# A change to a kernel

A Trainium2 kernel in raw Bass. Each change is traced through the code before it is run; then its result is given, and at the end why.

## The inputs

From the reference program:

~~~python
D_MODEL = 1024
BATCH = 1
SEQ = 256
DEPTH = 2
GRID_W = 64
CTX_LEN = 256
N_MOD = 9
D_FF = 2816
RMS_EPS = 1e-6
NEG_INF = -1e30
ROPE_THETA = 10000.0
N_MIX_GROUPS = 4
GROUP_W = D_MODEL // N_MIX_GROUPS
MIX_W = N_MIX_GROUPS * GROUP_W
MLA_HEADS = 4
MLA_NOPE = 64
MLA_ROPE = 32
MLA_V = GROUP_W // MLA_HEADS
MLA_Q_LORA = 256
MLA_KV_LORA = 128
MLA_QBLK = 128
NAT_HEADS = 4
NAT_HD = GROUP_W // NAT_HEADS
NAT_KR = 8
NAT_KC = 16
GDN_HEADS = 4
GDN_DK = 64
GDN_DV = GROUP_W // GDN_HEADS
GDN_CHUNK = 64
SSM_HEADS = 4
SSM_P = GROUP_W // SSM_HEADS
SSM_GROUPS = 2
SSM_STATE = 128
SSM_CHUNK = 128
CONV_K = 5
MLA_COLS = MLA_Q_LORA + MLA_KV_LORA + MLA_ROPE
NAT_COLS = 3 * GROUP_W
GDN_QK = GDN_HEADS * GDN_DK
GDN_QKV = 2 * GDN_QK + GDN_HEADS * GDN_DV
GDN_COLS = GDN_QKV + GROUP_W + 4 * GDN_HEADS
SSM_XBC = GROUP_W + 2 * SSM_GROUPS * SSM_STATE
SSM_COLS = GROUP_W + SSM_XBC + 2 * SSM_HEADS
IN_COLS = MLA_COLS + NAT_COLS + GDN_COLS + SSM_COLS
~~~

The reference program's inputs, by name, type and shape:

~~~text
x: float32 [1, 256, 1024]
c: float32 [1, 1024]
ctx: float32 [1, 256, 1024]
c_ctx: float32 [1024]
w_mod: float32 [2, 1024, 9216]
b_mod: float32 [2, 9216]
norm_g: float32 [2, 6, 1024]
ffn1_w1: float32 [2, 1024, 2816]
ffn1_w3: float32 [2, 1024, 2816]
ffn1_w2: float32 [2, 2816, 1024]
ffn2_w1: float32 [2, 1024, 2816]
ffn2_w3: float32 [2, 1024, 2816]
ffn2_w2: float32 [2, 2816, 1024]
w_in: float32 [2, 1024, 3256]
w_out: float32 [2, 1024, 1024]
mla_gq: float32 [2, 256]
mla_gkv: float32 [2, 128]
mla_wuq: float32 [2, 256, 384]
mla_wukv: float32 [2, 128, 512]
mla_gout: float32 [2, 256]
nat_rpb: float32 [2, 4, 15, 31]
nat_gout: float32 [2, 256]
gdn_conv_w: float32 [2, 5, 768]
gdn_a_log: float32 [2, 2, 4]
gdn_dt_bias: float32 [2, 2, 4]
gdn_gnorm: float32 [2, 64]
ssm_conv_w: float32 [2, 5, 768]
ssm_conv_b: float32 [2, 768]
ssm_a_log: float32 [2, 2, 4]
ssm_dt_bias: float32 [2, 2, 4]
ssm_d: float32 [2, 4]
ssm_gnorm: float32 [2, 256]
~~~

## The kernel

This version passes the check below. Parts that the changes do not touch are left out, as marked.

~~~python
from contextlib import ExitStack
import numpy as np
import concourse.bass as bass
from concourse import mybir
F32 = mybir.dt.float32
F32R = mybir.dt.float32r
ALU = mybir.AluOpType
ACT = mybir.ActivationFunctionType
AX = mybir.AxisListType.X
P = 128
RING = 4
SLOT = 8 * 272
EPS = 1e-6
NEG = -1e30
LEVELS = (5, 6)
C_IDENT, C_ONES, C_TRI, C_NEG, C_HALF, C_NATM = 0, 128, 256, 512, 768, 896
C_COS, C_SIN, C_ROT, C_PAIR, C_LEV = 960, 1216, 1472, 1504, 1536
C_FLIP = C_LEV + 2 * len(LEVELS) * P
C_DIR = C_FLIP + P
C_SEL = C_DIR + 2
C_TILE = C_SEL + 2
C_SPREAD = C_TILE + 4
C_END = C_SPREAD + 2 * P
def constants(grid_w, window, theta, rope, lat):
# ... lines 25 to 40 left out
    first = np.clip(q - window // 2, 0, grid_w - window)
# ... lines 42 to 66 left out
def trunk(nc, out, consts, x, c, ctx, c_ctx, w_mod, b_mod, norm_g, ffn1_w1, ffn1_w3, ffn1_w2,
# ... lines 68 to 70 left out
    LAYERS, D, _ = w_in.shape
    KC = D // P
    FF = ffn1_w1.shape[2]
    FB = FF // P
    LAT, CTX = x.shape[1], ctx.shape[1]
    T = LAT + CTX
    HALF = CTX
# ... lines 78 to 80 left out
    ROWS, RW = 4, 64
    NT = T // P
    MLA_SCALE, NAT_SCALE, GDN_SCALE = 96 ** -0.5, 64 ** -0.5, 64 ** -0.5
    PARTS = 2
    HB = FB // PARTS
    MOD_PIECES = NMOD * D // 256
    IN_PIECES = [[(1184, 256)], [(1440, 256)], [(1696, 256)], [(1952, 272)], [(2224, 256), (3248, 8)],
                 [(2480, 256)], [(2736, 256)], [(2992, 256)], [(0, 256)], [(256, 160)], [(416, 256)],
                 [(672, 256)], [(928, 256)]]
# ... lines 90 to 96 stand in the diff
    MOD_AFTER = {("up0", 0, 0): ("ffn0", 0), ("up1", 0, 0): ("ffn1", 0)}
    GAP_BEFORE = {("in", 0): ("gap0", 0), ("up0", 0, 1): ("gap1", 0), ("up0", 1, 0): ("gap2", 0),
                  ("in", 1): ("gap0", 1)}
    for l in range(LAYERS):
        stages += [((name, l, 0), count, True) for name, count in FFN_PIECES]
# ... lines 102 to 104 left out
    PIECES, SPLIT, SPLIT_PIECE = {}, [], []
# ... lines 106 to 110 left out
    for name, count, is_split in stages:
        for j in range(count):
# ... lines 113 to 115 left out
            if name in GAP_BEFORE and j == 0:
                for _ in range(MOD_PLAN[GAP_BEFORE[name]]):
                    next_piece(GAP_BEFORE[name], False)
# ... lines 119 to 125 stand in the diff
        if place is None or not 1 <= j <= MOD_PLAN[place]:
            return None
        return MOD_FIRST[place] + j - 1
    es = ExitStack()
    with es:
        ARENA = 30336
# ... lines 132 to 135 left out
        uT = sb("uT", [P, KC, T])
        cst_at = -(-nc.sbuf_base // 32) * 32
        cst = sb("cst", [P, C_END])
        ident_r = nc.alloc_sbuf_tensor_at("ident_r", [P, P], F32R, offset=cst_at + 4 * C_HALF)
        negmask_r = nc.alloc_sbuf_tensor_at("negmask_r", [P, 2, P], F32R, offset=cst_at + 4 * C_NEG)
        xT = sb("xT", [P, KC, T])
        ring = sb("ring", [P, RING, SLOT])
        prm = sb("prm", [P, LAYERS, 196])
        gpar = sb("gpar", [P, LAYERS, 36])
# ... lines 145 to 147 left out
        scT = sb("scT", [P, 2 * KC + 32])
# ... lines 149 to 155 left out
        ps = [es.enter_context(nc.psum_tensor(f"bank{b}", [P, 512], F32)) for b in range(8)]
        sems = {}
        def sem(name):
            if name not in sems:
                sems[name] = es.enter_context(nc.semaphore(name))
            return sems[name]
        ident = cst[:, C_IDENT:C_IDENT + P]
# ... lines 163 to 166 left out
        def view(at, *shape, parts=slice(0, P)):
            n = int(np.prod(shape))
            v = arena[parts, at:at + n]
            if len(shape) == 1:
                return v
            names = "abcd"[:len(shape)]
            return v.rearrange(f"p ({' '.join(names)}) -> p {' '.join(names)}",
                               **{k: s for k, s in zip(names, shape)})
        def rounded(name, at, *shape):
            return nc.alloc_sbuf_tensor_at(name, [P, *shape], F32R, offset=arena_at + 4 * at)
        uh, ul = rounded("uh", 0, KC, T), rounded("ul", 4096, KC, T)
        wh, wl = rounded("wh", 8192, 2, 2048), rounded("wl", 12288, 2, 2048)
        hh, hl = rounded("hh", 16384, HB, T), rounded("hl", 22016, HB, T)
        uTh, ul_in = rounded("uTh", ARENA, KC, T), rounded("ul_in", 15488, KC, T)
        wh_in, wl_in = rounded("wh_in", 19584, 2, SLOT), rounded("wl_in", 23936, 2, SLOT)
        sq = view(16384, KC, T)
        silu_t = view(27648, 2, T)
        sq_in, u_in = view(8192, KC, T), view(0, KC, T)
# ... lines 185 to 198 left out
        CIN = 4
# ... lines 200 to 233 left out
        tmp_s = view(27744, 2, 256)
        sc_s = uT[:, 4:6, :]
        xdt = uT[:, 6, :].rearrange("p (d n) -> p d n", d=2)
# ... lines 237 to 247 stand in the diff
        met = sem("met")
        def meeting(eng):
            count = [0]
            def meet():
                count[0] += 1
                eng.drain().then_inc(met, 1)
                eng.wait_ge(met, 4 * count[0])
            return meet
        def linked(eng, s):
            count = [0]
            def link(ins):
                count[0] += 1
                ins.then_inc(s, 1)
                eng.wait_ge(s, count[0])
# ... lines 262 to 269 left out
        row_copied, row_turned, mod_copied = sem("row_copied"), sem("row_turned"), sem("mod_copied")
        head_in = sem("head_in")
        cond_turned, cond_ready = sem("cond_turned"), sem("cond_ready")
        params_in, mla_w_in, nat_bias_in = sem("params_in"), sem("mla_w_in"), sem("nat_bias_in")
        setup_t, setup_copied = sem("setup_t"), sem("setup_copied")
        mod_ready = sem("mod_ready")
        x_ready, x_squared, x_scaled = sem("x_ready"), sem("x_squared"), sem("x_scaled")
        u_dve, u_act = sem("u_dve"), sem("u_act")
        sums_ready, rms_ready = sem("sums_ready"), sem("rms_ready")
# ... lines 279 to 283 left out
        UNITS = []
# ... lines 285 to 323 left out
        POST_BANK, PRE_BANK = 5, 4
# ... lines 325 to 330 left out
        def pre_halves(l, j):
            return halves(l, j == 2)
# ... lines 333 to 338 left out
        def wait_x(eng, q, m):
            if m in POOL_ADDS:
                eng.wait_ge(x_added, len(POOL_ADDS) * q + POOL_ADDS.index(m) + 1)
            else:
                eng.wait_ge(x_ready, (KC - len(POOL_ADDS)) * q + m + 1 - sum(a < m for a in POOL_ADDS))
# ... lines 344 to 355 left out
        def squares_of(j):
            return sq_in if j == 1 else sq
# ... lines 358 to 378 left out
        def _(sp):
            def piece(n, srcs):
                if n >= RING:
                    before = SPLIT[n - RING]
                    if before is None:
                        sp.wait_ge(mods_done, MOD_PIECE.index(n - RING) + 1)
                    else:
                        sp.wait_ge(wl_ready, before + 1)
                for dst, src in srcs:
                    sp.dma_start(dst, src).then_inc(weights_landed[n % RING], 16)
            def cols(n, k, w):
                return ring[:, n % RING, 0:k * w].rearrange("p (k w) -> p k w", k=k)
            def mod_piece(g):
                l, p = divmod(g, MOD_PIECES)
                n = MOD_PIECE[g]
                src = rows(w_mod[l])[:, :, p * 256:(p + 1) * 256]
                piece(n, [(cols(n, KC, 256)[:, h:h + 4, :], src[:, h:h + 4, :]) for h in (0, 4)])
            def mod_pieces(place, first=0, last=None):
                if place not in MOD_PLAN:
                    return
                for g in range(MOD_FIRST[place] + first, MOD_FIRST[place] + (last or MOD_PLAN[place])):
                    mod_piece(g)
            def up_srcs(w1, w3, part):
                def srcs(p, n):
                    dst = ring[:, n % RING, 0:2048].rearrange("p (w k n) -> p w k n", w=2, k=KC)
# ... lines 404 to 406 left out
            def down_srcs(w2, part):
                def srcs(p, n):
                    dst = cols(n, HB, P)
# ... lines 410 to 412 left out
            def ffn(l, f, w1, w3, w2):
                for part in range(PARTS):
                    up, down = up_srcs(rows(w1[l]), rows(w3[l]), part), down_srcs(rows(w2[l]), part)
                    for j, n in enumerate(PIECES[f"up{part}", l, f]):
                        piece(n, up(j, n))
                        if j == 0:
# ... lines 419 to 461 stand in the diff
                for j, ranges in enumerate(IN_PIECES):
                    n = PIECES["in", l][j]
                    dst = cols(n, KC, IN_WIDTH[j])
# ... lines 465 to 475 left out
                sp.dma_start(mlaw[:, 768:1280], mla_wukv[l]).then_inc(mla_w_in, 16)
                mod_pieces(("mix", l), last=RING)
                sp.wait_ge(pieces_done, SPLIT[PIECES["in", l][-1]] + 1)
                with nc.allow_non_contiguous_dma(reason="Toeplitz expansion of the window bias"):
                    for t in range(2):
                        for rq in range(2):
                            for h in range(NH):
                                at = ((l * NH + h) * 15 + 7 - (2 * t + rq)) * 31 + 15 - (RW - 1)
                                src = bass.AP(nat_rpb.tensor, at, [(1, RW), (31, ROWS), (1, RW)])
                                dst = natb[rq * RW:(rq + 1) * RW, t, h, :].rearrange("p (r k) -> p r k", r=ROWS)
                                sp.dma_start(dst, src).then_inc(nat_bias_in, 16)
                mod_pieces(("mix", l), first=RING)
                for j in range(OUT_PIECES):
                    n = PIECES["out", l][j]
                    dst = cols(n, KC, 256)
                    piece(n, [(dst[:, h:h + 4, :], wo[:, h:h + 4, j * 256:(j + 1) * 256]) for h in (0, 4)])
                ffn(l, 1, ffn2_w1, ffn2_w3, ffn2_w2)
            sp.wait_ge(sem("out_copied"), 4)
            sp.dma_start(out.rearrange("b (t p) n -> p (b t) n", p=P), view(0, 2, D)).then_inc(sem("stored"), 16)
            sp.wait_ge(sem("stored"), 16)
        @block.tensor
        def _(pe):
# ... lines 498 to 518 stand in the diff
                    turned = pe.matmul(bank[:, 256 + 2 * b:258 + 2 * b], mod_row[:, b * P:(b + 1) * P],
                                       cst[:, C_SEL:C_SEL + 2], start=True, stop=True)
# ... lines 521 to 532 stand in the diff
                def bank(g):
                    return ps[banks[(g - first) % len(banks)]]
                for g in range(first, last):
                    mod_product(g, bank(g), g if g == first else max(g - len(banks) + 1, first))
                    if g > first and len(banks) == 2:
                        mod_turn(g - 1, bank(g - 1))
                    if g == last - 1 or len(banks) == 1:
                        mod_turn(g, bank(g))
            def spread(n, bank, hs):
                pe.wait_ge(inverse_ready, n + 1)
                at = quadrants(hs)
                for i in tiles_of(hs):
                    last = pe.matmul(bank[:, i * P:(i + 1) * P],
                                     cst[at, C_TILE + i:C_TILE + i + 1].to_broadcast([P - at.start, P]),
                                     inverse[at, :], start=True, stop=True)
                last.then_inc(inverse_spread, 1)
            def token_sums(bank, squares, hs, first, last):
                for i in tiles_of(hs):
# ... lines 551 to 556 stand in the diff
                    pe.wait_ge(x_squared, 8 * (3 * l + j) + m + 1)
                    done = token_sums(ps[PRE_BANK], squares_of(j)[:, m, :], hs, m == 0, m == KC - 1)
                    if m == 2 and second[0] is not None:
                        mod_product(*second, second[0])
                    if m == 5 and second[0] is not None:
                        mod_turn(*second)
                done.then_inc(sums_ready, 1)
                if third[0] is not None:
                    mod_product(*third, third[0] - 1)
                spread(6 * l + 2 * j, ps[PRE_BANK], hs)
                if third[0] is not None:
                    mod_turn(*third)
            def postnorm(l, j, first):
# ... lines 570 to 576 left out
                token_sums(ps[POST_BANK], ysq_of(j), hs, False, True).then_inc(sums_ready, 1)
# ... lines 578 to 580 left out
            def gap(l, j):
                first, second, third = gap_mods(l, j)
# ... lines 583 to 590 left out
            def ffn(l, f, hs):
# ... lines 592 to 594 left out
                for part in range(PARTS):
                    g0 = FB * i + HB * part
                    for j, n in enumerate(PIECES[f"up{part}", l, f]):
                        b = SPLIT[n] % 2
                        pe.wait_ge(wl_ready, SPLIT[n] + 1)
# ... lines 600 to 603 left out
                        for g, k in order:
                            if fresh and g == 0:
                                wait_low(pe, l, 2 * f, k)
                            ws = slice((g * KC + k) * P, (g * KC + k + 1) * P)
                            last = split_product(ps[2 * (j % 2) + g][:, t0:T], (wh[:, b, ws], wl[:, b, ws]),
# ... lines 609 to 614 stand in the diff
                            mod_product(ffn_mod(l, f, part, j), ps[6], ffn_mod(l, f, part, j))
                    for j, n in enumerate(PIECES[f"down{part}", l, f]):
                        b = SPLIT[n] % 2
                        pe.wait_ge(wl_ready, SPLIT[n] + 1)
# ... lines 619 to 626 left out
            def proj(l):
                def product(n, k):
                    kind, j, c0, w, dest = UNITS[n]
# ... lines 630 to 641 left out
                pe.wait_ge(wl_ready, SPLIT[PIECES["in", l][0]] + 1)
# ... lines 643 to 649 left out
                for n in range(2, NU):
                    j = UNITS[n][1]
                    if j != UNITS[n - 1][1]:
                        pe.wait_ge(wl_ready, SPLIT[PIECES["in", l][j]] + 1)
# ... lines 654 to 926 left out
            def scan(l):
                for n in range(NT):
# ... lines 929 to 984 left out
                    pe.wait_ge(mod_copied, mods[1])
# ... lines 986 to 1024 left out
            def store():
                for m in range(KC):
                    wait_x(pe, 3 * LAYERS - 1, m)
                for t in range(2):
                    for i in range(2):
                        for m in range(4):
                            last = pe.transpose(ps[2 * t + i][:, m * P:(m + 1) * P],
                                                xT[:, 4 * i + m, CTX + t * P:CTX + (t + 1) * P], ident)
# ... lines 1033 to 1045 stand in the diff
                proj(l)
                meet()
                chunks(l)
# ... lines 1049 to 1058 left out
            store()
        @block.scalar
        def _(act):
# ... lines 1062 to 1080 stand in the diff
                    act.wait_ge(row_turned, g)
                A(mod_row[:, :], bank[:, 256:512], ACT.Copy).then_inc(row_copied, 1)
            def mod_column_out(g, bank):
                l, p = divmod(g, MOD_PIECES)
                act.wait_ge(row_turned, g + 1)
                A(modT[:, l, 2 * p:2 * p + 2, :], bank[:, 256:260].rearrange("p (b v) -> p b v", b=2),
                  ACT.Copy).then_inc(mod_copied, 1)
            def mod_work(first, last, banks=(6,)):
                def bank(g):
                    return ps[banks[(g - first) % len(banks)]]
                for g in range(first, last):
                    if g > first and len(banks) == 2:
                        mod_column_out(g - 1, bank(g - 1))
                    mod_row_out(g, bank(g))
                    if g == last - 1 or len(banks) == 1:
                        mod_column_out(g, bank(g))
            def round_piece(n, floats, high=wh):
                act.wait_ge(weights_landed[n % RING], 32 * (n // RING + 1))
                if SPLIT[n] >= 2:
                    act.wait_ge(pieces_done, SPLIT[n] - 1)
                A(high[:, SPLIT[n] % 2, 0:floats], ring[:, n % RING, 0:floats], ACT.Copy).then_inc(wh_ready, 1)
            def norm(n, bank, hs):
                act.wait_ge(sums_ready, n + 1)
                at = quadrants(hs)
                A(root[at, :], bank[at, 0:P], ACT.Sqrt, bias=epsc[at, 0:1], scale=1.0 / D).then_inc(rms_ready, 1)
# ... lines 1106 to 1114 left out
            def load_sqrt():
                A(small[:, 60:61], epsc[:, 0:1], ACT.Sqrt)
            def round_next(l, j):
# ... lines 1118 to 1120 left out
                if j2 == 1:
                    act.wait_ge(pieces_done, SPLIT[PIECES["down1", l, 0][-1]] + 1)
                    round_piece(PIECES["in", l2][0], KC * IN_WIDTH[0], wh_in)
                else:
                    round_piece(PIECES["up0", l2, j2 // 2][0], 2048)
            def prenorm(l, j, second=(None, None), third=(None, None)):
# ... lines 1127 to 1136 stand in the diff
                    if m == KC - 1 and second[0] is not None:
                        mod_column_out(*second)
# ... lines 1139 to 1144 stand in the diff
                        act.wait_ge(x_scaled, 8 * p + m + 1)
                        A(u[:, m, 0:CTX], u[:, m, 0:CTX], ACT.Identity, scale=gpre[:, j, m, 0:1],
                          bias=modT[:, l, 3 * j * KC + m, 0:1]).then_inc(u_act, 1)
                    act.wait_ge(u_dve, 8 * p + m + 1)
                    if 0 in hs:
                        act.wait_ge(u_act, 8 * p + m + 1)
                    A(high[:, m, t0:T], u[:, m, t0:T], ACT.Copy).then_inc(uh_ready, 1)
                    if m == 1 and third[0] is not None:
                        mod_column_out(*third)
            def gap(l, j):
                first, second, third = gap_mods(l, j)
# ... lines 1156 to 1165 left out
            def ffn(l, f, hs):
                t0 = HALF * hs[0]
                i = 2 * l + f
                for part in range(PARTS):
                    up, down = PIECES[f"up{part}", l, f], PIECES[f"down{part}", l, f]
                    g0 = FB * i + HB * part
                    for j in range(HB):
# ... lines 1173 to 1179 left out
                        act.wait_ge(gated, g0 + j + 1 + GATE_CREDIT)
                        A(hh[:, j, t0:T], silu_t[:, j % 2, t0:T], ACT.Copy).then_inc(hh_ready, 1)
                        if j and ffn_mod(l, f, part, j - 1) is not None:
# ... lines 1183 to 1188 stand in the diff
                        if j < KC - 1:
                            round_piece(down[j + 1], HB * P)
                        elif part + 1 < PARTS:
                            round_piece(PIECES[f"up{part + 1}", l, f][0], 2048)
# ... lines 1193 to 1196 left out
            def proj(l):
# ... lines 1198 to 1209 left out
                for n, (kind, j, c0, w, (to, b)) in enumerate(UNITS):
# ... lines 1211 to 1215 left out
                    if to == "cin":
# ... lines 1217 to 1219 left out
                        dst, src = cin[:, b % CIN, s0:2, 2:258], bank[:, :].rearrange("p (s n) -> p s n", s=2)[:, s0:2]
                    elif to == "krT":
                        dst, src = krT[64:96, :], bank[64:96, :]
                    elif to in ("cT", "nqkT"):
                        t0 = first_of(l, (to, b))
                        dst, src = {"cT": cT, "nqkT": nqkT}[to][:, b, t0:T], bank[:, t0:T]
                        scale = NAT_SCALE if to == "nqkT" and b < 2 else 1.0
                    else:
                        c1 = 256 if gates_only(l, (to, b)) else 0
                        dst = {"zgG": zgG, "zgS": zgS, "natv": natv}[to][:, b, c1:w]
                        src = bank[:, 0:w - c1]
                    A(dst, src, ACT.Copy, scale=scale).then_inc(proj_copied, 1)
# ... lines 1232 to 1382 left out
            def levels(l):
                def spread(dst, src, t):
                    for q in range(4):
                        o = slice(32 * q, 32 * q + 32)
                        at = src[o, :, :].rearrange("p x (d t h) -> p d t h x", d=2, t=NT)
                        last = A(dst.rearrange("p d (h n) -> p d h n", h=NH)[o, :, :, o], at[:, :, t], ACT.Copy)
                    return last
# ... lines 1390 to 1397 left out
                for t in range(NT):
                    w0 = (l * NT + t) * 2
                    for s in range(NLV):
                        c0 = w0 * NLV + 2 * s
                        for d in range(2):
                            act.wait_ge(sem("p1_ready"), c0 + d + 1)
                            A(P1[:, d, :], ps[2 + d][:, :], ACT.Copy).then_inc(sem("p1_copied"), 1)
# ... lines 1405 to 1429 left out
            def out_proj(l, hs):
                t0 = HALF * hs[0]
                for j in range(OUT_PIECES):
                    round_piece(PIECES["out", l][j], 2048)
                    if j == 0:
                        for m in range(KC):
                            A(uh[:, m, t0:T], uT[:, m, t0:T], ACT.Copy).then_inc(uh_ready, 1)
# ... lines 1437 to 1442 left out
            def store():
                for i in range(4):
                    act.wait_ge(sem("out_turned"), i + 1)
                    A(view(i * 512, 512), ps[i][:, :], ACT.Copy).then_inc(sem("out_copied"), 1)
            act.wait_ge(cond_turned, 1)
# ... lines 1448 to 1459 stand in the diff
                proj(l)
                meet()
                chunks(l)
# ... lines 1463 to 1473 left out
        def _(dve):
            meet = meeting(dve)
            link = linked(dve, sem("dve_link"))
            V = nc.vector
            TT, STT, TS = V.tensor_tensor, V.scalar_tensor_tensor, V.tensor_scalar
# ... lines 1479 to 1484 left out
            def setup():
                V.memset(epsc[:, 0:1], EPS)
                V.memset(epsc[:, 1:2], EPS * GDN_SCALE ** -2).then_inc(sem("const_set"), 1)
                for n in range(GATE_CREDIT):
                    V.memset(small[:, 52 + n:53 + n], 0.0).then_inc(gated, 1)
                    V.memset(small[:, 54 + n:55 + n], 0.0).then_inc(hl_ready, 1)
                for n in range(Y_CREDIT):
# ... lines 1492 to 1507 stand in the diff
                dve.wait_ge(mod_copied, MOD_PIECES * l + 12 * j + 8)
                both = modT[:, l, 3 * j * KC:(3 * j + 2) * KC, :]
                link(TT(both, both, wide(prm[:, l, 3 * j * KC:(3 * j + 2) * KC], 2), ALU.add))
                g = wide(prm[:, l, 72 + 2 * j * KC:72 + (2 * j + 1) * KC], 2)
                link(STT(gpre[:, j], part(l, 3 * j + 1), 1.0, g, ALU.add, ALU.mult))
                V.memset(small[:, 58:59], 0.0).then_inc(mod_ready, 1)
            def post_gains(l, j):
                dve.wait_ge(mod_copied, MOD_PIECES * l + 12 * j + 12)
# ... lines 1516 to 1519 left out
            def norm(n, hs):
                dve.wait_ge(rms_ready, n + 1)
                at = quadrants(hs)
                V.reciprocal(inverse[at, :], root[at, :]).then_inc(inverse_ready, 1)
            def split_in(l, j):
# ... lines 1525 to 1535 stand in the diff
                        if p:
                            wait_x(dve, p - 1, m)
                        TT(u[:, m, t0:T], xT[:, m, t0:T], ps[PRE_BANK][:, t0:T], ALU.mult).then_inc(x_scaled, 1)
                        dve.wait_ge(x_scaled, 8 * p + m + 1)
                        TS(u[:, m, CTX:T], u[:, m, CTX:T], gpre[:, j, m, 1:2],
                           modT[:, l, 3 * j * KC + m, 1:2], ALU.mult, ALU.add).then_inc(u_dve, 1)
                    if m % 2 == 1:
                        b = m - 1
                        dve.wait_ge(uh_ready, split_before(l, j) + b + 1)
                        TT(low[:, b, t0:T], u[:, b, t0:T], high[:, b, t0:T].bitcast(F32), ALU.subtract
                           ).then_inc(ul_ready, 1)
            def y_block(q, j, m, y1, y, t0):
# ... lines 1548 to 1550 left out
                dst = yacc if m == 0 else ysq_of(j)
                TT(dst[:, t0:T], y, y, ALU.mult).then_inc(y_sq, 1)
# ... lines 1553 to 1555 left out
            def postnorm(l, j, hs):
# ... lines 1557 to 1560 left out
                for m in range(KC + 1):
                    if m < KC:
                        y = uT[:, m, t0:T]
                        dve.wait_ge(y_gained, KC * q + m + 1)
                        TT(y, y, ps[POST_BANK][:, t0:T], ALU.mult).then_inc(y_scaled, 1)
                    if m and m - 1 not in POOL_ADDS:
                        dve.wait_ge(y_scaled, KC * q + m)
                        x = xT[:, m - 1, t0:T]
                        TT(x, x, uT[:, m - 1, t0:T], ALU.add).then_inc(x_ready, 1)
            def ffn(l, f, hs):
# ... lines 1571 to 1573 left out
                for part in range(PARTS):
                    up, down = PIECES[f"up{part}", l, f], PIECES[f"down{part}", l, f]
                    g0 = FB * i + HB * part
                    for j in range(HB):
                        if j < HB - 1:
                            split_rest(up[j + 1], 2048)
                        else:
                            split_rest(down[0], HB * P)
                        dve.wait_ge(pieces_done, SPLIT[up[j]] + 1)
                        dve.wait_ge(silu_done, g0 + j + 1)
                        ht = silu_t[:, j % 2, t0:T]
# ... lines 1585 to 1590 stand in the diff
                        if j < KC - 1:
                            split_rest(down[j + 1], HB * P)
                        elif part + 1 < PARTS:
                            split_rest(PIECES[f"up{part + 1}", l, f][0], 2048)
                        dve.wait_ge(pieces_done, SPLIT[down[j]] + 1)
                        y = uT[:, j, t0:T]
                        bank = ps[Y_BANKS[j % 2]][:, t0:T]
                        if part == 0:
                            V.tensor_copy(y, bank).then_inc(y_copied, 1)
# ... lines 1600 to 1604 left out
            def conv(l):
                dve.wait_ge(pads_zero, l + 1)
                for j in range(len(IN_PIECES)):
                    if j + 1 < len(IN_PIECES):
                        split_in(l, j + 1)
                    for b in [unit[4][1] for unit in UNITS if unit[1] == j and unit[4][0] == "cin"]:
                        dve.wait_ge(proj_copied, NU * l + CIN_UNIT[b] + 1)
                        s0 = first_of(l, ("cin", b)) // CTX
                        src = cin[:, b % CIN, s0:2, :]
                        dst = convT[:, b, :].rearrange("p (s n) -> p s n", s=2)[:, s0:2]
# ... lines 1615 to 1941 left out
            def add_out(n, ts, out_tm, from_state, within, tmp, egc, done):
                for d in range(2):
                    o = slice(d * 256, d * 256 + 256)
                    first = n % 2 == 0
                    dst = out_tm[:, ts[d], :]
# ... lines 1947 to 1955 left out
                last.then_inc(done, 1)
            def out_proj(l, hs):
# ... lines 1958 to 1965 left out
                for m in range(KC):
                    if m % 2 == 0 and m // 2 + 1 < OUT_PIECES:
                        split_rest(PIECES["out", l][m // 2 + 1], 2048)
                    dve.wait_ge(y_mixed, 8 * l + m + 1)
                    y = uT[:, m, t0:T]
                    V.tensor_copy(y, ps[Y_BANKS[m % 2]][:, t0:T]).then_inc(y_copied, 1)
# ... lines 1972 to 1981 stand in the diff
                meet()
                chunks(l)
                attention(l)
# ... lines 1985 to 1992 left out
        def _(pool):
            meet = meeting(pool)
# ... lines 1995 to 2001 left out
            def split_first(n, floats, parts=(wh, wl)):
                pool.wait_ge(wh_ready, SPLIT[n] + 1)
                pool.wait_ge(wl_ready, SPLIT[n])
                high, low = parts
                b = SPLIT[n] % 2
                G.tensor_tensor(low[:, b, 0:floats], ring[:, n % RING, 0:floats],
                                high[:, b, 0:floats].bitcast(F32), ALU.subtract).then_inc(wl_ready, 1)
            def postnorm(l, j, hs):
                t0 = HALF * hs[0]
                for m in POOL_ADDS:
                    pool.wait_ge(y_scaled, KC * (3 * l + j) + m + 1)
                    x = xT[:, m, t0:T]
                    G.tensor_tensor(x, x, uT[:, m, t0:T], ALU.add).then_inc(x_added, 1)
            def low_rest(l, j, t0, u, high, low):
                for m in range(1, KC, 2):
                    pool.wait_ge(uh_ready, split_before(l, j) + m + 1)
                    G.tensor_tensor(low[:, m, t0:T], u[:, m, t0:T], high[:, m, t0:T].bitcast(F32), ALU.subtract
                                    ).then_inc(ul_pool, 1)
# ... lines 2020 to 2028 stand in the diff
                split_first(PIECES["in", l][0], KC * IN_WIDTH[0], (wh_in, wl_in))
                postnorm(l, 0, post_halves(l, 0))
                prenorm(l, 1)
# ... lines 2032 to 2103 left out
    consts = constants(grid_w=64, window=16, theta=10000.0, rope=32, lat=inputs['x'].shape[1])
# ... lines 2105 to 2110 left out
~~~

## The check

Each version is built for the chip and then run in the instruction-level simulator with its race detector on. The run must end, and the outputs must be finite and agree with the reference within bounds. A version can fail by a data race, a semaphore race, a deadlock, NaN or inf, wrong values, a read of memory that it has not written, or a refusal by the build. The simulator fills memory that was never written with NaN and refuses most reads of bytes that still belong to an earlier tile.

## Change 1, to the kernel above

~~~diff
--- before.py
+++ after.py
@@ -90,7 +90,7 @@
     IN_WIDTH = [sum(w for _, w in ranges) for ranges in IN_PIECES]
     OUT_PIECES = D // 256
     FFN_PIECES = [(f"{way}{part}", count) for part in range(PARTS) for way, count in (("up", HB), ("down", KC))]
-    MOD_PLAN = {("start", 0): 8, ("ffn0", 0): 9, ("ffn1", 0): 3, ("gap0", 0): 3, ("mix", 0): 27, ("gap1", 0): 3,
+    MOD_PLAN = {("start", 0): RING, ("spare", 0): 4, ("ffn0", 0): 9, ("ffn1", 0): 3, ("gap0", 0): 3, ("mix", 0): 27, ("gap1", 0): 3,
                 ("gap2", 0): 3, ("gap0", 1): 3, ("mix", 1): 13}
     assert sum(MOD_PLAN.values()) == LAYERS * MOD_PIECES
     stages = [(("start", 0), MOD_PLAN["start", 0], False)]
@@ -119,7 +119,7 @@
     MOD_FIRST, MOD_PIECE = {}, []
     for place, count in MOD_PLAN.items():
         MOD_FIRST[place] = len(MOD_PIECE)
-        MOD_PIECE += PIECES[place]
+        MOD_PIECE += PIECES.get(place, [None] * count)
     FIRST_PIECES = [PIECES[name][0] for name in PIECES if name[0] in ("up0", "in")]
     def ffn_mod(l, f, part, j):
         place = MOD_AFTER.get((f"up{part}", l, f))
@@ -237,11 +237,13 @@
         xdc = uT[:, 7, :].rearrange("p (d n) -> p d n", d=2)
         fin_sq = view(20576, 2, NT, 256)
         xin = view(0, NT, D)
-        prow = view(4096, LAYERS, 2, P)
-        crow = view(4608, P)
+        prow = view(29184, LAYERS, 2, P)
+        crow = view(29696, P)
+        spare = view(8192, 4, 2048)
         uTf = uT[:, :, :].rearrange("p k t -> p (k t)")
-        HEAD_DMAS, PARAM_DMAS = 4, 1 + NT + LAYERS * 17
-        START_EARLY = 8
+        HEAD_DMAS, MOD_PARAM_DMAS, PARAM_DMAS = 4, LAYERS * 2, 2 + LAYERS * 15
+        START_MODS = MOD_PLAN["start", 0] + MOD_PLAN["spare", 0]
+        SETUP_AFTER = 9
         def rows(w):
             return w.rearrange("(k p) n -> p k n", p=P)
         weights_landed = [sem(f"weights_landed{s}") for s in range(RING)]
@@ -419,43 +421,54 @@
                             mod_pieces(GAP_BEFORE.get((f"up{part}", l, f)))
                         if ffn_mod(l, f, part, j) is not None:
                             mod_piece(ffn_mod(l, f, part, j))
+                        if (l, f, part, j) == (0, 0, 0, 4):
+                            params()
                     for j, n in enumerate(PIECES[f"down{part}", l, f]):
                         piece(n, down(j, n))
-            sp.dma_start(cst[:, 0:C_LEV], consts[:, 0:C_LEV]).then_inc(head_in, 16)
-            sp.dma_start(cst[:, C_FLIP:C_END], consts[:, C_FLIP:C_END]).then_inc(head_in, 16)
+            sp.dma_start(cst[:, 0:C_TRI], consts[:, 0:C_TRI]).then_inc(head_in, 16)
+            sp.dma_start(cst[:, C_DIR:C_END], consts[:, C_DIR:C_END]).then_inc(head_in, 16)
             sp.dma_start(crow[0:8, :], c_ctx.rearrange("(k p) -> k p", p=P)).then_inc(head_in, 16)
             sp.dma_start(crow[8:16, :], c[0].rearrange("(k p) -> k p", p=P)).then_inc(head_in, 16)
-            mod_pieces(("start", 0), last=RING)
             for t in range(NT):
                 src = (ctx if t < 2 else x)[0, (t % 2) * P:(t % 2 + 1) * P, :]
-                sp.dma_start(xin[:, t, :], src).then_inc(params_in, 16)
-            dmas = NT
+                sp.dma_start(xin[:, t, :], src).then_inc(sem("x_in"), 16)
+            mod_pieces(("start", 0))
             for l in range(LAYERS):
-                a, b = prow[:, l, 0, :], prow[:, l, 1, :]
-                rows_of = [(a[0:72], b_mod[l].rearrange("(m p) -> m p", p=P)),
-                           (a[72:120], norm_g[l].rearrange("j (m p) -> (j m) p", p=P)),
-                           (b[0:30], gdn_conv_w[l].rearrange("k (m p) -> (k m) p", p=P)),
-                           (b[30:60], ssm_conv_w[l].rearrange("k (m p) -> (k m) p", p=P)),
-                           (b[60:66], ssm_conv_b[l].rearrange("(m p) -> m p", p=P)),
-                           (b[66:68], mla_gq[l].rearrange("(m p) -> m p", p=P)),
-                           (b[68:69], mla_gkv[l].rearrange("(m p) -> m p", p=P)),
-                           (b[69:71], mla_gout[l].rearrange("(m p) -> m p", p=P)),
-                           (b[71:73], nat_gout[l].rearrange("(m p) -> m p", p=P)),
-                           (b[73:75], ssm_gnorm[l].rearrange("(m p) -> m p", p=P)),
-                           (b[75:76, 0:64], gdn_gnorm[l].rearrange("(m p) -> m p", p=64)),
-                           (b[75:76, 64:128], gdn_gnorm[l].rearrange("(m p) -> m p", p=64))]
-                for at, gp, sp_ in ((0, gdn_dt_bias, ssm_dt_bias), (16, gdn_a_log, ssm_a_log)):
-                    for kind, par in enumerate((gp, sp_)):
-                        dst = gpar[:, l, at:at + 16].rearrange("p (d k h) -> p d k h", d=2, k=2)[:, :, kind, :]
-                        rows_of.append((dst, par[l].partition_broadcast(P)))
-                rows_of.append((gpar[:, l, 32:36], ssm_d[l].partition_broadcast(P)))
-                for dst, src in rows_of:
-                    sp.dma_start(dst, src).then_inc(params_in, 16)
-                dmas += len(rows_of)
-            sp.dma_start(cst[:, C_LEV:C_FLIP], consts[:, C_LEV:C_FLIP]).then_inc(params_in, 16)
-            dmas += 1
-            assert dmas == PARAM_DMAS
-            mod_pieces(("start", 0), first=RING)
+                a = prow[:, l, 0, :]
+                for dst, src in ((a[0:72], b_mod[l].rearrange("(m p) -> m p", p=P)),
+                                 (a[72:120], norm_g[l].rearrange("j (m p) -> (j m) p", p=P))):
+                    sp.dma_start(dst, src).then_inc(sem("mod_params_in"), 16)
+            for i in range(MOD_PLAN["spare", 0]):
+                g = MOD_FIRST["spare", 0] + i
+                src = rows(w_mod[0])[:, :, g * 256:(g + 1) * 256]
+                dst = spare[:, i, :].rearrange("p (k w) -> p k w", k=KC)
+                for h in (0, 4):
+                    sp.dma_start(dst[:, h:h + 4, :], src[:, h:h + 4, :]).then_inc(sem(f"spare_landed{i}"), 16)
+            def params():
+                dmas = 2
+                sp.dma_start(cst[:, C_TRI:C_LEV], consts[:, C_TRI:C_LEV]).then_inc(params_in, 16)
+                sp.dma_start(cst[:, C_LEV:C_DIR], consts[:, C_LEV:C_DIR]).then_inc(params_in, 16)
+                for l in range(LAYERS):
+                    b = prow[:, l, 1, :]
+                    rows_of = [(b[0:30], gdn_conv_w[l].rearrange("k (m p) -> (k m) p", p=P)),
+                               (b[30:60], ssm_conv_w[l].rearrange("k (m p) -> (k m) p", p=P)),
+                               (b[60:66], ssm_conv_b[l].rearrange("(m p) -> m p", p=P)),
+                               (b[66:68], mla_gq[l].rearrange("(m p) -> m p", p=P)),
+                               (b[68:69], mla_gkv[l].rearrange("(m p) -> m p", p=P)),
+                               (b[69:71], mla_gout[l].rearrange("(m p) -> m p", p=P)),
+                               (b[71:73], nat_gout[l].rearrange("(m p) -> m p", p=P)),
+                               (b[73:75], ssm_gnorm[l].rearrange("(m p) -> m p", p=P)),
+                               (b[75:76, 0:64], gdn_gnorm[l].rearrange("(m p) -> m p", p=64)),
+                               (b[75:76, 64:128], gdn_gnorm[l].rearrange("(m p) -> m p", p=64))]
+                    for at, gp, sp_ in ((0, gdn_dt_bias, ssm_dt_bias), (16, gdn_a_log, ssm_a_log)):
+                        for kind, par in enumerate((gp, sp_)):
+                            dst = gpar[:, l, at:at + 16].rearrange("p (d k h) -> p d k h", d=2, k=2)[:, :, kind, :]
+                            rows_of.append((dst, par[l].partition_broadcast(P)))
+                    rows_of.append((gpar[:, l, 32:36], ssm_d[l].partition_broadcast(P)))
+                    for dst, src in rows_of:
+                        sp.dma_start(dst, src).then_inc(params_in, 16)
+                    dmas += len(rows_of)
+                assert dmas == PARAM_DMAS
             for l in range(LAYERS):
                 ffn(l, 0, ffn1_w1, ffn1_w3, ffn1_w2)
                 wi, wo = rows(w_in[l]), rows(w_out[l])
@@ -498,21 +511,21 @@
             meet = meeting(pe)
             def landed(n):
                 pe.wait_ge(weights_landed[n % RING], 32 * (n // RING + 1))
-            def setup():
-                pe.wait_ge(params_in, 16 * PARAM_DMAS)
-                pe.wait_ge(mod_copied, START_EARLY)
-                for l in range(LAYERS):
-                    for r, (at, n) in enumerate(((0, 120), (120, 76))):
-                        last = pe.transpose(ps[0][:, l * 196 + at:l * 196 + at + n], prow[0:n, l, r, :],
-                                            ident[0:n, 0:n])
-                last.then_inc(setup_t, 1)
+            def setup_x():
+                pe.wait_ge(sem("x_in"), 16 * NT)
                 for m in range(KC):
-                    if m == 6:
-                        pe.wait_ge(setup_copied, 1)
+                    if m >= 6:
+                        pe.wait_ge(sem("x_copied"), m - 5)
                     for t in range(NT):
-                        last = pe.transpose(ps[(2 + m) % 8][:, t * P:(t + 1) * P],
+                        last = pe.transpose(ps[2 + m % 6][:, t * P:(t + 1) * P],
                                             xin[:, t, m * P:(m + 1) * P], ident)
                     last.then_inc(setup_t, 1)
+            def setup_params(r, bank):
+                width = (120, 76)[r]
+                for l in range(LAYERS):
+                    last = pe.transpose(bank[:, l * width:(l + 1) * width], prow[0:width, l, r, :],
+                                        ident[0:width, 0:width])
+                last.then_inc(sem("params_turned"), 1)
             def mod_turn(g, bank):
                 pe.wait_ge(row_copied, g + 1)
                 for b in range(2):
@@ -521,12 +534,18 @@
                 turned.then_inc(row_turned, 1)
             def mod_product(g, bank, bank_free):
                 n = MOD_PIECE[g]
-                landed(n)
+                if n is None:
+                    i = g - MOD_FIRST["spare", 0]
+                    pe.wait_ge(sem(f"spare_landed{i}"), 32)
+                    weights = spare[:, i, :]
+                else:
+                    landed(n)
+                    weights = ring[:, n % RING, :]
                 if bank_free:
                     pe.wait_ge(mod_copied, bank_free)
                 for k in range(KC):
                     at = slice(32 * (k % 4), 32 * (k % 4) + 32)
-                    product = pe.matmul(bank[at, 256:512], scT[:, 2 * k:2 * k + 32], ring[:, n % RING, k * 256:(k + 1) * 256],
+                    product = pe.matmul(bank[at, 256:512], scT[:, 2 * k:2 * k + 32], weights[:, k * 256:(k + 1) * 256],
                                         start=k < 4, stop=k >= 4)
                 product.then_inc(mods_done, 1)
             def mod_work(first, last, banks=(6,)):
@@ -551,6 +570,11 @@
                     done = pe.matmul(bank[32 * i:32 * i + 32, 0:P], ones[:, 0:32], squares[:, i * P:(i + 1) * P],
                                      start=first, stop=last)
                 return done
+            def start_sums():
+                for m in range(KC):
+                    pe.wait_ge(x_squared, m + 1)
+                    done = token_sums(ps[PRE_BANK], squares_of(0)[:, m, :], (0, 1), m == 0, m == KC - 1)
+                done.then_inc(sums_ready, 1)
             def prenorm(l, j, second=(None, None), third=(None, None)):
                 hs = pre_halves(l, j)
                 for m in range(KC):
@@ -609,6 +633,9 @@
                                                  (uh[:, k, t0:T], ul[:, k, t0:T]), k == 0, k == KC - 1)
                             if k == KC - 1:
                                 last.then_inc((w1_done, pieces_done)[g], 1)
+                        if (l, f, part, j) == (0, 0, 0, SETUP_AFTER):
+                            pe.wait_ge(params_in, 16 * PARAM_DMAS)
+                            setup_params(1, ps[POST_BANK])
                         if j and ffn_mod(l, f, part, j - 1) is not None:
                             mod_turn(ffn_mod(l, f, part, j - 1), ps[6])
                         if ffn_mod(l, f, part, j) is not None:
@@ -1033,13 +1060,16 @@
                         last.then_inc(sem("out_turned"), 1)
             pe.wait_ge(head_in, 16 * HEAD_DMAS)
             pe.transpose(ps[1][:, 0:16], crow[0:16, :], ident[0:16, 0:16]).then_inc(cond_turned, 1)
+            setup_x()
             pe.wait_ge(cond_ready, 1)
-            mod_work(0, START_EARLY, banks=(6, 0))
-            setup()
-            meet()
-            mod_work(START_EARLY, MOD_PLAN["start", 0], banks=(6, 0))
-            prenorm(0, 0)
-            pe.wait_ge(mod_copied, MOD_PLAN["start", 0])
+            mod_work(0, 4, banks=(0, 1))
+            start_sums()
+            pe.wait_ge(sem("mod_params_in"), 16 * MOD_PARAM_DMAS)
+            setup_params(0, ps[2])
+            mod_work(4, 6, banks=(0, 1))
+            spread(0, ps[PRE_BANK], (0, 1))
+            mod_work(6, START_MODS, banks=(0, 1))
+            pe.wait_ge(mod_copied, START_MODS)
             for l in range(LAYERS):
                 ffn(l, 0, pre_halves(l, 0))
                 gap(l, 0)
@@ -1062,19 +1092,18 @@
             meet = meeting(act)
             link = linked(act, sem("act_link"))
             A = nc.scalar.activation
-            def setup():
+            def setup_mod_params():
+                act.wait_ge(sem("params_turned"), 1)
+                A(prm[:, :, 0:120], ps[2][:, 0:LAYERS * 120].rearrange("p (l n) -> p l n", l=LAYERS), ACT.Copy
+                  ).then_inc(sem("mod_params_set"), 1)
+            def setup_params():
+                act.wait_ge(sem("params_turned"), 2)
+                A(prm[:, :, 120:196], ps[POST_BANK][:, 0:LAYERS * 76].rearrange("p (l n) -> p l n", l=LAYERS), ACT.Copy
+                  ).then_inc(sem("params_set"), 1)
                 act.wait_ge(params_in, 16 * PARAM_DMAS)
-                act.wait_ge(sem("const_set"), 1)
-                act.wait_ge(setup_t, 1)
-                A(prm[:, :, :].rearrange("p l n -> p (l n)"), ps[0][:, 0:LAYERS * 196], ACT.Copy
-                  ).then_inc(setup_copied, 1)
-                for m in range(KC):
-                    act.wait_ge(setup_t, 2 + m)
-                    A(xT[:, m, :], ps[(2 + m) % 8][:, :], ACT.Copy).then_inc(setup_copied, 1)
                 A(ident_r[:, :], ident, ACT.Copy)
                 A(negmask_r[:, :, :], cst[:, C_NEG:C_NEG + 2 * P].rearrange("p (d n) -> p d n", d=2), ACT.Copy)
-                for l in range(LAYERS):
-                    link(A(gpar[:, l, 16:32], gpar[:, l, 16:32], ACT.Exp))
+                A(gpar[:, :, 16:32], gpar[:, :, 16:32], ACT.Exp).then_inc(sem("gpar_exp"), 1)
             def mod_row_out(g, bank):
                 act.wait_ge(mods_done, g + 1)
                 if g:
@@ -1127,10 +1156,8 @@
                 hs = pre_halves(l, j)
                 t0 = HALF * hs[0]
                 p = 3 * l + j
-                u, high = (u_in, uTh) if j == 1 else (uT, uh)
                 for m in range(KC):
-                    if p:
-                        wait_x(act, p - 1, m)
+                    wait_x(act, p - 1, m)
                     A(squares_of(j)[:, m, t0:T], xT[:, m, t0:T], ACT.Square).then_inc(x_squared, 1)
                     if m == 4 and second[0] is not None:
                         mod_row_out(*second)
@@ -1139,6 +1166,12 @@
                 norm(6 * l + 2 * j, ps[PRE_BANK], hs)
                 if third[0] is not None:
                     mod_row_out(*third)
+                prenorm_blocks(l, j, third)
+            def prenorm_blocks(l, j, third=(None, None)):
+                hs = pre_halves(l, j)
+                t0 = HALF * hs[0]
+                p = 3 * l + j
+                u, high = (u_in, uTh) if j == 1 else (uT, uh)
                 act.wait_ge(mod_ready, p + 1)
                 for m in range(KC):
                     if 0 in hs:
@@ -1183,6 +1216,8 @@
                             mod_column_out(ffn_mod(l, f, part, j - 1), ps[6])
                         if ffn_mod(l, f, part, j) is not None:
                             mod_row_out(ffn_mod(l, f, part, j), ps[6])
+                        if (l, f, part, j) == (0, 0, 0, SETUP_AFTER):
+                            setup_params()
                     if part == PARTS - 1:
                         load_sqrt()
                     for j in range(KC):
@@ -1448,12 +1483,15 @@
             act.wait_ge(sem("sc_zero"), 1)
             A(scT[:, 0:2 * KC].rearrange("p (k v) -> p v k", v=2), ps[1][:, 0:16].rearrange("p (v k) -> p v k", v=2),
               ACT.Silu).then_inc(cond_ready, 1)
-            mod_work(0, START_EARLY, banks=(6, 0))
-            setup()
-            meet()
-            mod_work(START_EARLY, MOD_PLAN["start", 0], banks=(6, 0))
+            act.wait_ge(sem("const_set"), 1)
+            load_sqrt()
+            mod_work(0, 4, banks=(0, 1))
+            setup_mod_params()
+            norm(0, ps[PRE_BANK], (0, 1))
+            mod_work(4, 6, banks=(0, 1))
+            mod_work(6, START_MODS, banks=(0, 1))
             round_piece(PIECES["up0", 0, 0][0], 2048)
-            prenorm(0, 0)
+            prenorm_blocks(0, 0)
             for l in range(LAYERS):
                 ffn(l, 0, pre_halves(l, 0))
                 gap(l, 0)
@@ -1492,16 +1530,24 @@
                     V.memset(small[:, 56 + n:57 + n], 0.0).then_inc(y_copied, 1)
             def split_rest(n, floats, parts=(wh, wl)):
                 dve.wait_ge(wh_ready, SPLIT[n] + 1)
-                if SPLIT[n] and SPLIT_PIECE[SPLIT[n] - 1] in FIRST_PIECES:
+                if SPLIT[n] > 1 and SPLIT_PIECE[SPLIT[n] - 1] in FIRST_PIECES:
                     dve.wait_ge(wl_ready, SPLIT[n])
                 at = ring[:, n % RING, 0:floats]
                 high, low = parts
                 b = SPLIT[n] % 2
                 TT(low[:, b, 0:floats], at, high[:, b, 0:floats].bitcast(F32), ALU.subtract
                    ).then_inc(wl_ready, 1)
+            def setup_x():
+                for m in range(KC + 1):
+                    if m < KC:
+                        dve.wait_ge(setup_t, m + 1)
+                        V.tensor_copy(xT[:, m, :], ps[2 + m % 6][:, :]).then_inc(sem("x_copied"), 1)
+                    if m:
+                        dve.wait_ge(sem("x_copied"), m)
+                        TT(sq[:, m - 1, :], xT[:, m - 1, :], xT[:, m - 1, :], ALU.mult).then_inc(x_squared, 1)
             def neg_a():
-                for l in range(LAYERS):
-                    link(TS(gpar[:, l, 16:32], gpar[:, l, 16:32], -1.0, None, ALU.mult))
+                dve.wait_ge(sem("gpar_exp"), 1)
+                TS(gpar[:, :, 16:32], gpar[:, :, 16:32], -1.0, None, ALU.mult).then_inc(sem("gpar_set"), 1)
             def part(l, i):
                 return modT[:, l, i * KC:(i + 1) * KC, :]
             def pre_gains(l, j):
@@ -1525,11 +1571,15 @@
                 split_rest(PIECES["in", l][j], KC * IN_WIDTH[j], (wh_in, wl_in))
             def prenorm(l, j):
                 hs = pre_halves(l, j)
+                n = 6 * l + 2 * j
+                pre_gains(l, j)
+                norm(n, hs)
+                prenorm_blocks(l, j)
+            def prenorm_blocks(l, j):
+                hs = pre_halves(l, j)
                 t0 = HALF * hs[0]
                 p, n = 3 * l + j, 6 * l + 2 * j
                 u, high, low = (u_in, uTh, ul_in) if j == 1 else (uT, uh, ul)
-                pre_gains(l, j)
-                norm(n, hs)
                 dve.wait_ge(inverse_spread, n + 1)
                 for m in range(KC + 1):
                     if m < KC:
@@ -1585,6 +1635,8 @@
                         TT(ht, ht, ps[2 * (j % 2) + 1][:, t0:T], ALU.mult).then_inc(gated, 1)
                         dve.wait_ge(hh_ready, g0 + j + 1)
                         TT(hl[:, j, t0:T], ht, hh[:, j, t0:T].bitcast(F32), ALU.subtract).then_inc(hl_ready, 1)
+                        if (l, f, part, j) == (0, 0, 0, SETUP_AFTER):
+                            neg_a()
                     if part == PARTS - 1:
                         post_gains(l, 2 * f)
                     for j in range(KC):
@@ -1972,10 +2024,15 @@
                     y_block(q, 1, m, y_before(l, 1) + m + 1, y, t0)
                 postnorm(l, 1, hs)
             setup()
-            meet()
-            neg_a()
+            setup_x()
+            norm(0, (0, 1))
+            dve.wait_ge(sem("mod_params_set"), 1)
+            pre_gains(0, 0)
+            split_rest(PIECES["up0", 0, 0][0], 2048)
+            prenorm_blocks(0, 0)
             for l in range(LAYERS):
-                prenorm(l, 0)
+                if l:
+                    prenorm(l, 0)
                 ffn(l, 0, pre_halves(l, 0))
                 prenorm(l, 1)
                 conv(l)
@@ -2020,9 +2077,9 @@
             def prenorm(l, j):
                 low_rest(l, j, HALF * pre_halves(l, j)[0], *((u_in, uTh, ul_in) if j == 1 else (uT, uh, ul)))
             G.memset(scT[:, :], 0.0).then_inc(sem("sc_zero"), 1)
-            meet()
             for l in range(LAYERS):
-                split_first(PIECES["up0", l, 0][0], 2048)
+                if l:
+                    split_first(PIECES["up0", l, 0][0], 2048)
                 if l:
                     postnorm(l - 1, 2, post_halves(l - 1, 2))
                 prenorm(l, 0)
~~~

### Trace

1. The diff in order.
 - `MOD_PLAN`: "start" falls from 8 to RING = 4, and "spare" takes 4. `MOD_PIECE` holds None for spare pieces.
 - `prow` and `crow` move to 29184 and 29696. `spare` is at 8192. DMA counts are split.
 - SP: a shorter head; x before the weights; `mod_params_in`, `spare_landed{i}`; `params()` after up piece j=4.
 - PE: `setup_x` (banks 2..7), `setup_params`, `mod_product` from spare, `start_sums` (PRE_BANK = 4), and a hook at j=9.
 - ACT: split setup, `prenorm_blocks`, hook at j=9. DVE: x copies and squares, `neg_a` at j=9, the first `split_rest`. Pool: first split removed. All four engines drop one `meet()`.

2. Plan arithmetic: 4+4+9+3+3+27+3+3+3+13 = 72 = 2*36, so the assert holds. `MOD_FIRST["spare",0]` is 4, hence g = 4..7 with columns g*256 of `w_mod[0]`, which are the former start pieces 4..7. Ring pieces 0..3 are start, and piece 4 is the first up piece. `MOD_PIECE.index(0)+1` = 1, so it waits for `mods_done` 1. The None entries sit at their own indices and shift nothing wrongly.

3. Parameter DMAs: per layer 10 rows, 4 gate rows and 1 `ssm_d` make 15, so 2+30 = 32 = `PARAM_DMAS`. Mod parameters: 2*2 = 4. Four x DMAs match `16 * NT`. Each spare piece has two DMAs, matching the wait for 32.

4. Arena space. `xin` is 0..4096, `spare` 8192..16384, `sq` 16384..20480, `hl` ends at 27648, `silu_t` ends at 28672, `prow` is 29184..29696 and `crow` 29696..29824, below 30336. Does `spare` meet wh/wl too early? `wh` is first written by `round_piece` after `mod_work(6, START_MODS)`, whose last `mod_column_out` waits for `row_turned` 8, after product 7. `wl` follows `wh_ready`. That is ordered.

5. Does `uh` overwrite `xin` (both from 0) while PE reads? ACT's `uh` write waits for `u_dve`, which DVE raises after all x copies, each behind `setup_t`. No conflict.

6. Constants before `params()`: PE uses ident, ones, `C_SEL`, `C_TILE` (and above), all in 0..256 or from `C_DIR` on, which the head loads. `ident_r` and `negmask_r` are written over cst only after ACT waits for `params_in`. This holds.

7. Banks 0 and 1: the cond transpose is in bank 1, and PE waits for `cond_ready` 1 before product 1. g=2 waits for `mod_copied` 1, and g=4 for 4. PE waits for `START_MODS` before the ffn. Closed.

8. PE `setup_x`: block m goes to bank 2+m%6, giving m=0→2, 1→3, 2→4, 3→5, 4→6, 5→7, 6→2, 7→3. m=6 waits for `x_copied` 1 and m=7 for 2. Reuse of banks 2 and 3 is right. After the loop PE knows only that two copies are done, so bank 4 is not known to be free.

9. DVE `setup_x`: m=0: copy 0. m=1: copy 1, `x_copied` ≥ 1, square 0. m=2: copy 2 (reads bank 4), square 1. m=8: square 7. So `x_squared` = 1 comes after copies 0 and 1, with copy 2 queued behind square 0.

10. PE `start_sums`, m=0: `pe.wait_ge(x_squared, m + 1)` is 1, then `token_sums(ps[PRE_BANK], ...)` with start true writes bank 4, columns 0:128, four quadrants. Copy 2 reads `ps[2 + 2 % 6]`, which is bank 4, all 512 columns. Does anything order copy 2 before that matmul? The `x_squared` value met is 1, given by square 0, which precedes copy 2. From m=1 on, value 2 comes after copy 2, but the m=0 write is already issued.

11. Could an indirect edge close it? Between `setup_x` and `start_sums` PE runs `mod_work(0, 4)`, waiting for `cond_ready`, `weights_landed`, `row_copied` and `mod_copied`. ACT on that stretch waits for `cond_turned`, `sc_zero`, `const_set` (raised in DVE `setup()`, before `setup_x`), `mods_done` and `row_turned`. None of them follows copy 2. SP's ring pieces 0..3 wait for nothing. Only time, with the weights landing after x, keeps them apart. The Trainium skill's PSUM page says a TensorE write with a VectorE read on one bank and quadrant is a collision and needs a semaphore guard. The pair is unordered.

12. Parameter bank 2: `setup_params(0, ps[2])` comes after `x_squared` 8, so copy 6 is done. ACT reads it before `mod_copied` 5, and PE's wait for 8 precedes ffn writes to bank 2. Clean.

13. Deadlock check. DVE norm(0) needs `rms_ready` 1, ACT norm needs `sums_ready` 1 and `params_turned` 1, and PE supplies both before `mod_work(4, 6)`. `spread(0)` then waits for `inverse_ready` 1, which DVE gives. `pre_gains` waits for `mod_copied` 8, reached by `mod_work(6, 8)` with no DVE help. No cycle.

14. First split: DVE alone now makes `wl_ready` steps for splits 0 and 1, so dropping the wait through `SPLIT[n] > 1` loses nothing. `x_squared` is raised by DVE for 1..8 and by ACT later, and ACT's later increments come after `sums_ready` 1. No semaphore mix.

15. j=9 hook: `params()` is issued after up piece 4, so PE's wait at j=9 can be met. Bank 5 held block 3, copied long before. `Y_BANKS` is not printed, so bank 5 against the down products is undecided. `gpar` is set at j=9, before the meeting ahead of `chunks`; `conv` reads after `proj_copied`, later in ACT's queue than the prm write.

16. Weighing: counts, spaces and waits hold except one place. The m=0 matmul of `start_sums` into bank 4 is unordered with DVE's copy of block 2 out of bank 4. The wait it uses is one step short on every schedule, though the usual timing hides it from the values. The forecast is a data race on PSUM bank 4; the doubt is whether the detector reports it when the accesses lie far apart in time.

Verdict before the run: it fails with a data race (chance of passing: 27 in 100).

### Result

The version failed with a data race.

~~~text
PsumBankConflict: PSUM bank conflict (core 0): PE WRITE(bank4) and the earlier DVE READ(bank4) both use PSUM bank 4, partitions 0-31, and nothing orders them: the earlier instruction is DVE instruction #12 and engine PE is only synchronized with DVE instructions through #11.
Prior Instruction I-16034 : DVE TensorCopy wait:S[setup_t]>=3 out=[dt.float32@xT_set+1024:[[4096, 128], [1, 512]]] in=[dt.float32@bank4_set:[[512, 128], [1, 512]]]  update:S[x_copied]++1
Current Instruction I-1006 :  PE Matmult wait:S[x_squared]>=1 out=[dt.float32@bank4_set:[[512, 32], [1, 128]]] in=[dt.float32@arena_set+16384:[[30336, 128], [1, 128]], dt.float32@cst_set+128:[[2440, 128], [1, 32]]] start_tensor_calc=True stop_tensor_calc=False tile_size=(128, 32) tile_position=(0, 0) 
~~~

## Trying a fix

Step 10 found it: Matmult I-1006 writes bank4 on `x_squared` >= 1, while TensorCopy I-16034 (`setup_t` >= 3, DVE #12) reads bank4; PE is ordered only through #11. PE must wait for that third copy, so `x_copied` 3, before `start_sums` writes.

~~~diff
--- before.py
+++ after.py
@@ -572,4 +572,5 @@
                 return done
             def start_sums():
+                pe.wait_ge(sem("x_copied"), 3)
                 for m in range(KC):
                     pe.wait_ge(x_squared, m + 1)
~~~

Only DVE raises `x_copied`, once per block, so 3 means that block 2 has left bank 4. PE issues every transpose before this wait, so DVE can reach it without PE and no cycle appears. Blocks 3 to 7 use other banks, and bank 2 is reused only after `x_squared` 8. The remaining risk is a second fault at the unprinted lines, such as the use of bank 5 or of the moved `prow` around the hook at j=9. Chance of passing: 83 in 100.

The patched version passed the check.

The pass confirms that the one added wait removes the reported conflict and that the check finds no second fault; the patched version was not run on a chip. It cures the fault and gives up only the overlap of the first sum with copy 2. At m = 0, a wait for `x_squared` 2 would also do. "bank 2 is reused only after `x_squared` 8" is false for block 6, which reuses it after `x_copied` 1.

## Why change 1 failed

When another engine reuses a PSUM bank and quadrant, its write must be ordered after the last read there, by a wait for a count raised once that read is complete or by a chain of such waits; a count raised by earlier work of the reading engine does not cover it. The earlier kernel had ACT do the copies, then `meet()`, before `prenorm(0, 0)` wrote the bank.

By the Trainium skill's PSUM page, a TensorE write beside a VectorE read in one bank and quadrant is a hardware error with wrong read data. No semaphore prevents it in the failing version, but the four modulation products in between probably leave copy 2 finished; whether the overlap occurs on a chip was not tested.

The trace in hindsight. The forecast before the run was right, and steps 8 to 11 decided it. The recounts of 72 modulation pieces, 32 parameter DMAs and `x_copied` waits of 1 and 2 hold.

Step 16's doubt, whether accesses far apart in time are reported, is settled: the checker judges order. The pass of the patched version supports the clean findings on spaces, the spare pieces and the absence of deadlock. Step 15 left bank 5 against `Y_BANKS` open on unprinted lines; the patched version passed with the same use of bank 5.

To carry over. When a full meeting is replaced by per-block semaphores, check for each reused PSUM bank that the awaited count, or a chain of waits, comes after the last read of that bank, especially where a software-pipelined loop raises it before the next block's copy.
